# A change to a kernel

A Trainium2 kernel in Tile. Each change is traced through the code before it is run; then its result is given, and at the end why.

## The inputs

From the reference program:

~~~python
D_MODEL = 1024
BATCH = 1
SEQ = 1024
DEPTH = 1
DEC_BATCH = 8
DEC_SEQ = 1
PAST_LEN = 8192
PAGE_SIZE = 128
A_HEADS = 4
A_DK = 128
A_DV = 128
A_KWIDTH = A_HEADS * A_DK
A_WIDTH = A_HEADS * A_DV
CONV_WIDTH = 4
CONV_CH = 2 * A_KWIDTH + A_WIDTH
DELTA_CHUNK = 64
B_GROUPS = 4
B_WIDTH = D_MODEL // 2
B_CHUNK = 128
MEM_LEN = 256
C_HEADS = 4
C_DH = 128
C_WIDTH = C_HEADS * C_DH
N_BRANCH = 3
EPS = 1e-6
SPLIT_SIZES = (A_KWIDTH, A_KWIDTH, A_WIDTH, A_HEADS, A_HEADS, A_WIDTH,
               B_WIDTH, B_WIDTH, B_WIDTH, C_WIDTH, C_WIDTH, N_BRANCH * D_MODEL)
IN_COLS = sum(SPLIT_SIZES)
kernel_name = "hybrid_delta_chunkmlp_memxattn_step"
_first_inputs = setup_inputs
_narrow_inputs = setup_inputs
~~~

The reference program's inputs, by name, type and shape:

~~~text
x_prompt: float32 [1, 1024, 1024]
x_sample: float32 [8, 1, 1024]
cache_mem_k: float32 [1, 8, 256, 4, 128]
cache_mem_v: float32 [1, 8, 256, 4, 128]
state_delta: float32 [1, 8, 4, 128, 128]
state_conv: float32 [1, 8, 3, 1536]
mem_prompt: float32 [1, 256, 1024]
norm_g: float32 [1, 1024]
w_in: float32 [1, 1024, 7688]
conv_w: float32 [1, 4, 1536]
a_log: float32 [1, 4]
dt_bias: float32 [1, 4]
a_norm_g: float32 [1, 128]
ln_v_g: float32 [1, 512]
ln_v_b: float32 [1, 512]
w_spatial: float32 [1, 4, 128, 128]
b_spatial: float32 [1, 4, 128]
mem_norm_g: float32 [1, 1024]
w_mem_kv: float32 [1, 1024, 1024]
w_br_a: float32 [1, 512, 1024]
w_br_b: float32 [1, 512, 1024]
w_br_c: float32 [1, 512, 1024]
b_gate: float32 [1, 3, 1024]
w_out: float32 [1, 1024, 1024]
final_norm_g: float32 [1024]
~~~

## The kernel

This version passes the check below. Parts that the changes do not touch are left out, as marked.

~~~python
from contextlib import ExitStack
import numpy as np
import concourse.bass as bass
import concourse.bacc as bacc
import concourse.tile as tile
from concourse import mybir
from concourse._compat import with_exitstack
from concourse.bass_utils import run_bass_kernel_spmd
from concourse.masks import make_identity
F32 = mybir.dt.float32
F32R = mybir.dt.float32r
I32 = mybir.dt.int32
# ... lines 13 to 16 left out
DRAM = bass.MemoryType.DRAM
P = 128
D = 1024
T = 1024
NB = 8
NT = T + NB
KT = D // P
NW = 344
NS = 3
H = 4
CC = 8
MEM = 256
EPS = 1e-6
DKS = 128 ** -0.5
NEG = -1.0e30
O_Q, O_K, O_V, O_AB, O_AG = 0, 512, 1024, 1536, 1544
O_BU, O_BV, O_BG, O_CQ, O_CG, O_MG = 2056, 2568, 3080, 3592, 4104, 4616
# ... lines 34 to 82 left out
class Streams:
    def __init__(self):
        self.items = []
    def add(self, gen):
        self.items.append([gen, 0])
# ... lines 88 to 96 left out
    def until(self, cond):
        while not cond():
            assert self.items
            self.tick()
@with_exitstack
def tile_mixer_step(ctx: ExitStack, tc: tile.TileContext, a):
    nc = tc.nc
    V, S, G, PE, SP = nc.vector, nc.scalar, nc.gpsimd, nc.tensor, nc.sync
    ctx.enter_context(tc.manual_schedule())
    run = Streams()
    tick = run.tick
    done = set()
    def pool(name, bufs=1, **kw):
        return tc.tile_pool(name=name, bufs=bufs, **kw)
    def scoped(st, name, bufs=1, side="left"):
        return st.enter_context(pool(name, bufs, side=side, reuse_waits="tile"))
    const = ctx.enter_context(pool("const"))
    hst = ExitStack()
    big = scoped(hst, "big", side="right")
    wp = ctx.enter_context(pool("wp", 2))
    sm = ctx.enter_context(pool("sm", 2))
    dr = ctx.enter_context(pool("dr", 1, space=DRAM))
# ... lines 119 to 121 left out
    def tp():
        return ps.tile([P, 512], F32, tag="tp", name="tp", bufs=2)
    def dl():
        return ps.tile([P, 512], F32, tag="dl", name="dl", bufs=4)
    def f32(ap):
        return ap.bitcast(F32)
    def split(hi, lo, src):
        S.copy(out=hi, in_=src)
        V.tensor_tensor(out=lo, in0=src, in1=f32(hi), op=ALU.subtract)
    def rsqrt_ops(out, x, tag):
# ... lines 132 to 136 left out
        for _ in range(3):
            yield V.tensor_tensor(out=t, in0=out, in1=out, op=ALU.mult)
            yield V.scalar_tensor_tensor(out=t, in0=t, scalar=0.5, in1=x, op0=ALU.mult, op1=ALU.mult)
            yield V.scalar_tensor_tensor(
                out=out, in0=t, scalar=1.5, in1=out, op0=ALU.subtract, op1=ALU.mult, reverse0=True
            )
    def rsqrt(out, x, tag):
        for _ in rsqrt_ops(out, x, tag):
            pass
    def rsqrt_slow(out, x, tag, per=4):
        for i, _ in enumerate(rsqrt_ops(out, x, tag)):
            if i % per == per - 1:
                yield
# ... lines 150 to 153 left out
    colv = const.tile([P, 89], F32, name="colv")
    c_bg, c_cw, c_an = 16, 40, 88
    hTh = big.tile([P, KT, NT], F32R, name="hTh")
    hTl = big.tile([P, KT, NT], F32R, name="hTl")
    def transpose(out, in_):
        p = in_.shape[0]
        PE.transpose(out, in_, ident[:p, :p])
# ... lines 161 to 184 stand in the diff
            nk = order[i][3]
            raws[i] = wp.tile([P, KT, P], F32, tag="raw", name="raw", bufs=3)[:, :nk]
            S.dma_start(out=raws[i], in_=order[i][2])
    def w_split(i, slow=True):
        if i < len(order) and i not in splits:
            nk = order[i][3]
            hi = wp.tile([P, KT, P], F32R, tag="whi", name="whi")[:, :nk]
            lo = wp.tile([P, KT, P], F32R, tag="wlo", name="wlo")[:, :nk]
            splits[i] = (hi, lo)
            S.copy(out=hi, in_=raws[i])
# ... lines 195 to 209 stand in the diff
    def mm3(out, wh, wl, rh, rl, nk, ticks=True, ks=None):
        ks = list(range(nk)) if ks is None else ks
        for k in ks:
            for i, (w, r) in enumerate(((wh, rh), (wh, rl), (wl, rh))):
                PE.matmul(out, lhsT=w(k), rhs=r(k), start=(k == 0 and i == 0), stop=(k == nk - 1 and i == 2))
            if ticks and k % 2 == 1:
                tick()
    def h_group(w, n):
        sl = slice(n * NW, (n + 1) * NW)
# ... lines 219 to 226 stand in the diff
        n_t = len(srcs)
        ss = np_.tile([P, n_t], F32, tag="nss", name="nss")
        r = np_.tile([P, n_t], F32, tag="nrs", name="nrs")
        xs = []
        V.memset(ss, 1.0)
        for i, src in enumerate(srcs):
            n = src.shape[0]
            if loaded is None:
                x = np_.tile([P, D], F32, tag="x", name="x")[:n]
# ... lines 236 to 238 left out
            xn = np_.tile([P, D], F32, tag="xn", name="xn", bufs=2)[:n]
            S.activation(out=xn, in_=x, func=AF.Square, accum_out=ss[:n, i:i + 1])
            xs.append((x, n))
            yield
        V.tensor_scalar(out=ss, in0=ss, scalar1=1.0 / D, scalar2=EPS, op0=ALU.mult, op1=ALU.add)
        yield from rsqrt_slow(r, ss, tag, 1)
        for i, (x, n) in enumerate(xs):
            xn = np_.tile([P, D], F32, tag="xn", name="xn", bufs=2)[:n]
# ... lines 247 to 250 left out
            for b in range(2):
# ... lines 252 to 255 left out
                cs = slice(c0 + i * P, c0 + i * P + n)
# ... lines 257 to 266 left out
        SP.dma_start(out=x[:srcs[i].shape[0]], in_=srcs[i])
# ... lines 268 to 270 left out
    SP.dma_start(out=ng_bc, in_=a["norm_g"].partition_broadcast(P))
# ... lines 272 to 277 left out
    SP.dma_start(out=vrow[0:8], in_=a["norm_g"].rearrange("(k p) -> k p", p=P))
    SP.dma_start(out=vrow[8:16], in_=a["mem_norm_g"].rearrange("(k p) -> k p", p=P))
    SP.dma_start(out=vrow[16:40], in_=a["b_gate"].rearrange("b (k p) -> (b k) p", p=P))
    SP.dma_start(out=vrow[40:88], in_=a["conv_w"].rearrange("j (k p) -> (j k) p", p=P))
    SP.dma_start(out=vrow[88:89], in_=a["a_norm_g"].unsqueeze(0))
    scr = np_.tile([24, 1536], F32, name="scr", bufs=1)
    SP.dma_start(out=scr, in_=a["state_conv"].rearrange("b j c -> (b j) c"))
# ... lines 285 to 291 left out
        V.tensor_copy(out=colv, in_=t[:, :89])
# ... lines 293 to 296 left out
        V.tensor_copy(out=scT, in_=t[:, :288].rearrange("p (i n) -> p i n", i=12))
# ... lines 298 to 309 left out
    for _ in n_a:
        pass
    for i in range(2):
        for _ in w_split(i, slow=False):
# ... lines 314 to 318 left out
    ya_d, bv_d, ug_d, yc_d, yb_d = (
        [dr.tile([P, NT], F32, name=f"{n}{h}") for h in range(H)] for n in ("ya", "bv", "ug", "yc", "yb")
    )
    gate_d = {}
    def stage():
        return wp.tile([P, NT], F32, tag="stg", name="stg", bufs=3)
    def bc4(x):
        return x.unsqueeze(2).to_broadcast([P, x.shape[1], P])
# ... lines 327 to 329 left out
    def conv_gen(ti, dstk, raw, key):
# ... lines 331 to 333 left out
        S.copy(out=crow, in_=t[:11, :P])
        cs = slice(ti * P, (ti + 1) * P)
        SP.dma_start(out=a["sc_prompt"][:, cs], in_=crow[0:3])
        SP.dma_start(out=a["sc_sample"][:, 2, cs], in_=crow[3:11])
# ... lines 338 to 341 left out
        V.tensor_scalar(out=d, in0=raw[:, 0:T], scalar1=cw[0], scalar2=None, op0=ALU.mult)
        V.tensor_scalar(out=e, in0=s[:, 0], scalar1=cw[0], scalar2=None, op0=ALU.mult)
# ... lines 344 to 349 left out
        S.activation(out=dstk, in_=dstk, func=AF.Silu)
        done.add(key)
    def qkv_tile(name, h):
        if name == "k":
            kq_t[h] = xp.tile([P, 2, NT], F32, tag="kq", name="kq")
            v_t[h] = xp.tile([P, NT], F32, tag="vt", name="vt")
        ti, dstk = {
            "k": (4 + h, kq_t[h][:, 0]),
            "v": (8 + h, v_t[h]),
            "q": (h, kq_t[h][:, 1]),
        }[name]
        raw = xp.tile([P, 3 + NT], F32, tag="xraw", name="xraw", bufs=2)
        G.memset(raw[:, 0:3], 0.0)
        def evac(n, sl, o):
            S.copy(out=raw[:, 3 + n * NW:3 + (n + 1) * NW], in_=o)
            if n == NS - 1:
                run.add(conv_gen(ti, dstk, raw, (name, h)))
        return evac
    e_k, e_v = qkv_tile("k", 0), qkv_tile("v", 0)
    w_pos[0] = 2
    w2 = [splits.pop(0), splits.pop(1)]
    for n in range(NS):
        last = ("na", 2), ("nb", 2), ("ncc", 2)
        run.until(lambda: last[n] in done)
# ... lines 374 to 380 stand in the diff
    G.affine_select(
        out=mask, in_=mask, pattern=[[1, P]], compare_op=ALU.is_ge, fill=NEG, base=0, channel_multiplier=-1
    )
    ut = dp.tile([P, P], F32, name="ut")
# ... lines 385 to 388 left out
    SP.dma_start(out=al_bc[:, 0], in_=a["a_log"].partition_broadcast(P))
    SP.dma_start(out=al_bc[:, 1], in_=a["dt_bias"].partition_broadcast(P))
# ... lines 391 to 394 left out
    wab = dp.tile([P, KT, 8], F32, name="wab")
    SP.dma_start(out=wab, in_=w_in_v[:, :, O_AB:O_AB + 8])
    wab2 = dp.tile([P, KT, 16], F32R, name="wab2")
    split(wab2[:, :, 0:8], wab2[:, :, 8:16], wab)
    ab = dp.tile([16, 9 * P], F32, tag="r", name="ab")
    G.memset(ab[:, NT:], 0.0)
    beta = dp.tile([P, H, 9], F32, name="beta")
# ... lines 402 to 405 left out
    ekd = dp.tile([P, H, CC], F32, name="ekd")
# ... lines 407 to 409 left out
    for n in range(NS):
        sl = slice(n * NW, (n + 1) * NW)
# ... lines 412 to 417 left out
        S.copy(out=ab[:, sl], in_=o)
    def gates_gen():
        sel = dp.tile([16, 8], F32, name="sel")
        V.tensor_tensor(out=sel, in0=ident[:16, 0:8], in1=ident[:16, 8:16], op=ALU.add)
# ... lines 422 to 426 left out
        V.tensor_copy(out=abt, in_=t[:, :72].rearrange("p (i t h) -> p t h i", i=9, t=2))
        yield
        S.activation(out=beta, in_=abt[:, 0], func=AF.Exp, scale=-1.0)
        z = abt[:, 1]
        V.tensor_tensor(out=z, in0=z, in1=al_bc[:, 1].unsqueeze(2).to_broadcast([P, H, 9]), op=ALU.add)
        e1 = dp.tile([P, H, 9], F32, name="e1")
        V.tensor_scalar(out=e1, in0=z, scalar1=-1.0, scalar2=None, op0=ALU.mult)
        V.tensor_tensor(out=e1, in0=z, in1=e1, op=ALU.min)
        S.activation(out=e1, in_=e1, func=AF.Exp)
        S.activation(out=al_bc[:, 0], in_=al_bc[:, 0], func=AF.Exp)
        yield
        V.tensor_scalar(out=beta, in0=beta, scalar1=1.0, scalar2=None, op0=ALU.add)
        V.reciprocal(out=beta, in_=beta)
        s1 = dp.tile([P, H, 9], F32, name="s1")
        V.tensor_scalar(out=s1, in0=e1, scalar1=2.0, scalar2=None, op0=ALU.add)
        V.reciprocal(out=s1, in_=s1)
        V.tensor_tensor(out=s1, in0=s1, in1=e1, op=ALU.mult)
        s2 = dp.tile([P, H, 9], F32, name="s2")
        V.tensor_tensor(out=s2, in0=s1, in1=s1, op=ALU.mult)
        V.tensor_scalar(out=e1, in0=s2, scalar1=2.0 / 17.0, scalar2=None, op0=ALU.mult)
# ... lines 447 to 451 left out
        V.scalar_tensor_tensor(out=e1, in0=e1, scalar=2.0, in1=s1, op0=ALU.add, op1=ALU.mult)
        V.scalar_tensor_tensor(out=z, in0=z, scalar=0.0, in1=e1, op0=ALU.max, op1=ALU.add)
# ... lines 454 to 457 left out
        V.tensor_copy(out=gp, in_=g[:, :, :CC])
# ... lines 459 to 465 left out
        S.copy(out=gcr, in_=t[:32, 128:256])
        SP.dma_start(out=gcd, in_=gcr)
        sbg = dr.tile([NB, 2, H], F32, name="sbg")
        SP.dma_start(out=sbg[:, 0], in_=beta[:NB, :, 8])
        SP.dma_start(out=sbg[:, 1], in_=g[:NB, :, 8])
        tg = t[:, 32:64].rearrange("p (h c) -> p h c", h=H)
        V.tensor_copy(out=gc, in_=t[:, 0:32].rearrange("p (h c) -> p h c", h=H))
        V.tensor_tensor(out=ekd, in0=tg, in1=gc, op=ALU.subtract)
        S.activation(out=egl, in_=tg, func=AF.Exp)
        S.activation(out=eg, in_=gc, func=AF.Exp)
        S.activation(out=ekd, in_=ekd, func=AF.Exp)
        sbb = dp.tile([P, NB, 2, H], F32, name="sbb")
        SP.dma_start(out=sbb, in_=sbg.rearrange("b t h -> (b t h)").partition_broadcast(P))
        done.add("gates")
        yield 5
        V.tensor_copy(out=bs, in_=sbb[:, :, 0].rearrange("p b h -> p h b"))
        S.activation(out=as_, in_=sbb[:, :, 1].rearrange("p b h -> p h b"), func=AF.Exp)
        done.add("sgates")
    ag_t = {}
    def sample_gen(h):
        kq, vs = kq_s[h]
        ks, qs = kq[:, 0], kq[:, 1]
        st = dp.tile([P, NB, P], F32, tag="st", name="st")
        SP.dma_start(out=st, in_=a["state_delta"][:, h].rearrange("b k v -> k b v"))
        pr = sm.tile([P, 3, NB], F32, tag="pr", name="pr")
        V.tensor_tensor(out=pr[:, 0], in0=ks, in1=ks, op=ALU.mult)
        V.tensor_tensor(out=pr[:, 1], in0=qs, in1=qs, op=ALU.mult)
        V.tensor_tensor(out=pr[:, 2], in0=ks, in1=qs, op=ALU.mult)
# ... lines 494 to 497 left out
        V.tensor_scalar(out=ssn, in0=t[:, 0:24], scalar1=EPS, scalar2=None, op0=ALU.add)
        kqd = sm.tile([P, NB], F32, tag="kqd", name="kqd")
        V.tensor_copy(out=kqd, in_=t[:, 16:24])
# ... lines 501 to 503 left out
        V.tensor_scalar(out=rn[:, 8:16], in0=rn[:, 8:16], scalar1=DKS, scalar2=None, op0=ALU.mult)
        kqn = sm.tile([P, 2, NB], F32, tag="kqn", name="kqn")
        V.tensor_tensor(out=kqn, in0=kq, in1=rn.rearrange("p (t b) -> p t b", t=2), op=ALU.mult)
        V.tensor_tensor(out=kqd, in0=kqd, in1=rn[:, 0:8], op=ALU.mult)
        V.tensor_tensor(out=kqd, in0=kqd, in1=rn[:, 8:16], op=ALU.mult)
# ... lines 509 to 515 left out
        V.tensor_tensor(out=d, in0=r[:, 0], in1=as_[:, h], op=ALU.mult)
        o = sm.tile([P, NB], F32, tag="do", name="do")
        V.tensor_tensor(out=o, in0=r[:, 1], in1=as_[:, h], op=ALU.mult)
        V.tensor_tensor(out=d, in0=vs, in1=d, op=ALU.subtract)
        V.tensor_tensor(out=d, in0=d, in1=bs[:, h], op=ALU.mult)
        yield
        V.tensor_tensor(out=kqd, in0=kqd, in1=d, op=ALU.mult)
        V.tensor_tensor(out=o, in0=o, in1=kqd, op=ALU.add)
        o2 = sm.tile([P, NB], F32, tag="do2", name="do2")
        V.tensor_tensor(out=o2, in0=o, in1=o, op=ALU.mult)
# ... lines 526 to 530 left out
        S.copy(out=drow, in_=t[:NB, P:2 * P])
        V.tensor_scalar(out=o2, in0=t[:, 0:8], scalar1=1.0 / P, scalar2=EPS, op0=ALU.mult, op1=ALU.add)
        dd = dr.tile([NB, P], F32, tag="ddr", name="ddr", bufs=4)
        SP.dma_start(out=dd, in_=drow)
        dbc = dp.tile([P, NB, P], F32, tag="dbc", name="dbc")
        SP.dma_start(out=dbc, in_=dd.rearrange("b v -> (b v)").partition_broadcast(P))
# ... lines 537 to 550 left out
        while ("ag", h) not in done:
            yield
        V.scalar_tensor_tensor(
            out=ag_t[h][:, T:NT], in0=o, scalar=colv[:, c_an:c_an + 1], in1=ag_t[h][:, T:NT], op0=ALU.mult, op1=ALU.mult
        )
        done.add(("sample", h))
    def junk():
        return dp.tile([P, P], F32, tag="junk", name="junk", bufs=2)
    def delta_gen(h):
        while not {("k", h), ("v", h), ("q", h), "gates"} <= done:
            yield
        yield 1
        kq, vt = kq_t[h], v_t[h]
        kqs = sm.tile([P, 2, NB], F32, tag="kqs", name="kqs")
        G.tensor_copy(out=kqs, in_=kq[:, :, T:NT])
        vss = sm.tile([P, NB], F32, tag="vss", name="vss")
        G.tensor_copy(out=vss, in_=vt[:, T:NT])
# ... lines 568 to 573 stand in the diff
        r = dp.tile([P, CC, P], F32, tag="r", name="r")
        ssk = sm.tile([P, CC], F32, tag="ssk", name="ssk")
        cj = sm.tile([P, CC], F32, tag="cj", name="cj")
        ck = sm.tile([P, CC], F32, tag="ck", name="ck")
        nk = sm.tile([P, CC], F32, tag="nk", name="nk")
        halves = [slice(0, 4), slice(4, 8)]
        kt = []
        for cs in halves:
            t = dl().rearrange("p (c n) -> p c n", c=4)
            kt.append(t)
# ... lines 584 to 607 stand in the diff
            )
            if c % 4 == 3:
# ... lines 610 to 622 stand in the diff
            sl = slice(c * P, (c + 1) * P)
            PE.matmul(t, lhsT=kq[:, 0, sl], rhs=kq[:, :, sl], start=True, stop=True)
            V.scalar_tensor_tensor(
                out=LA[:, :, c], in0=t, scalar=cj[:, c:c + 1],
                in1=E[:, c].unsqueeze(1).to_broadcast([P, 2, P]), op0=ALU.mult, op1=ALU.mult,
# ... lines 628 to 632 left out
        ld = dr.tile([CC, 4, 32, 32], F32, tag="ld", name="ld", bufs=2)
        for b in range(4):
            SP.dma_start(out=ld[:, b].rearrange("c j i -> j c i"), in_=LA[bsl[b], 0, :, bsl[b]])
        Lt = dp.tile([P, 32, 32], F32, tag="E", name="Lt")
        ldv = ld.rearrange("c b j i -> (c b) j i")
        for q in range(4):
            SP.dma_start(out=Lt[bsl[q]], in_=ldv)
        X = dp.tile([P, 8, 32], F32, tag="X", name="X")
# ... lines 641 to 662 stand in the diff
            V.tensor_tensor(
                out=tm,
                in0=X[:, 0:m, j:j + 1].to_broadcast([P, m, n]),
                in1=Lt[:, j:j + 1, j + 1:32].to_broadcast([P, m, n]),
                op=ALU.mult,
            )
            V.tensor_tensor(out=X[:, 0:m, j + 1:32], in0=X[:, 0:m, j + 1:32], in1=tm, op=ALU.subtract)
            if j % 2 == 1:
                yield
        ud = dr.tile([CC, 4, 8, 4, 32], F32, tag="ud", name="ud", bufs=2)
        udv = ud.rearrange("c b m q i -> (c b) q m i")
        for q in range(4):
# ... lines 675 to 681 stand in the diff
        V.transpose(out=TA[b1, :, b1], in_=U[b1, :, b1])
        yield 1
        pn = dp.tile([P, CC, 32], F32, tag="pn", name="pn")
        t1 = dl()[:, :256].rearrange("p (c n) -> p c n", c=CC)
        t2 = dl()[:, :256].rearrange("p (c n) -> p c n", c=CC)
        for c in range(CC):
            PE.matmul(t1[b1, c], lhsT=LA[b0, 0, c, b1], rhs=TA[b0, c, b0], start=True, stop=True)
            PE.matmul(t2[b3, c], lhsT=LA[b2, 0, c, b3], rhs=T2[b2, c], start=True, stop=True)
# ... lines 690 to 692 left out
        t3 = dl()[:, :512].rearrange("p (t c n) -> p t c n", t=2, c=CC)
        t4 = dl()[:, :256].rearrange("p (c n) -> p c n", c=CC)
        for c in range(CC):
            PE.matmul(t3[b1, 0, c], lhsT=U[b1, c, b1], rhs=pn[b1, c], start=True, stop=True)
            PE.matmul(t4[b2, c], lhsT=pn[b3, c], rhs=U[b3, c, b3], start=True, stop=True)
            PE.matmul(t3[b0, 1, c], lhsT=pn[b1, c], rhs=U[b1, c, b1], start=True, stop=True)
        V.tensor_copy(out=TA[b1, :, b0], in_=t3[b1, 0])
        S.copy(out=U[b2, :, b3], in_=t4[b2])
        S.copy(out=U[b0, :, b1], in_=t3[b0, 1])
# ... lines 702 to 704 left out
        t1 = dl().rearrange("p (c n) -> p c n", c=CC)
# ... lines 706 to 751 left out
        V.tensor_scalar(out=ms, in0=ms, scalar1=1.0 / P, scalar2=EPS, op0=ALU.mult, op1=ALU.add)
        ro = sm.tile([P, CC], F32, tag="ro", name="ro")
        yield from rsqrt_slow(ro, ms, "ro")
        V.tensor_tensor(out=ro, in0=ro, in1=rq, op=ALU.mult)
        V.tensor_tensor(out=o_t, in0=o_t, in1=bc4(ro), op=ALU.mult)
        while ("ag", h) not in done:
            yield
        yield 1
        for half in range(2):
            t = dl()
            for c in range(4):
                transpose(t[:, c * P:(c + 1) * P], o_t[:, half * 4 + c])
            sl = slice(half * 512, half * 512 + 512)
            V.scalar_tensor_tensor(
                out=ag_t[h][:, sl], in0=t, scalar=colv[:, c_an:c_an + 1], in1=ag_t[h][:, sl], op0=ALU.mult, op1=ALU.mult
            )
            yield
        while ("sample", h) not in done:
            yield
        SP.dma_start(out=ya_d[h], in_=ag_t[h])
        done.add(("delta", h))
    def delta_all():
# ... lines 774 to 841 stand in the diff
    SP.dma_start(out=mg_bc, in_=a["mem_norm_g"].partition_broadcast(P))
    run.add(
# ... lines 844 to 850 stand in the diff
    SP.dma_start(out=ws00[:, 0], in_=a["w_spatial"][:, 0, 0].partition_broadcast(NB))
    SP.dma_start(out=ws00[:, 1], in_=a["b_spatial"][:, 0].partition_broadcast(NB))
    bsp = bp.tile([P, H, P], F32, name="bsp")
    SP.dma_start(out=bsp, in_=a["b_spatial"].rearrange("g t -> (g t)").partition_broadcast(P))
    ln_bc = bp.tile([P, 2, 512], F32, name="ln_bc")
    SP.dma_start(out=ln_bc[:, 0], in_=a["ln_v_g"].partition_broadcast(P))
    SP.dma_start(out=ln_bc[:, 1], in_=a["ln_v_b"].partition_broadcast(P))
    wsT = bp.tile([P, H, P], F32, name="wsT")
    for g_ in range(H):
        G.affine_select(
            out=wsr[:, g_], in_=wsr[:, g_], pattern=[[-1, P]], compare_op=ALU.is_ge, fill=0.0, base=0,
            channel_multiplier=1,
        )
    def b_gen():
        yield 4
        t = tp().rearrange("p (g n) -> p g n", g=H)
        for g_ in range(H):
            transpose(t[:, g_], wsr[:, g_])
        S.copy(out=wsT, in_=t)
        yield
        vn = []
        def b_load(i):
            n = P if i < 8 else NB
            bt = bp.tile([P, H, P], F32, tag="bt", name="bt", bufs=2)[:, :, :n]
# ... lines 875 to 913 left out
        for g_ in range(H):
            ug = bp.tile([P, NT], F32, tag="ug", name="ug")
            SP.dma_start(out=ug, in_=ug_d[g_])
            yield 4
            cs = slice(g_ * P, (g_ + 1) * P)
            for half in range(2):
                t = tp().rearrange("p (c n) -> p c n", c=4)
                for c in range(4):
                    PE.matmul(t[:, c], lhsT=vn[half * 4 + c][:, cs], rhs=wsT[:, g_], start=True, stop=True)
                sl = slice(half * 512, half * 512 + 512)
                s = bp.tile([P, 512], F32, tag="sp", name="sp")
                V.tensor_tensor(
                    out=s.rearrange("p (c n) -> p c n", c=4), in0=t,
                    in1=bsp[:, g_].unsqueeze(1).to_broadcast([P, 4, P]), op=ALU.add,
                )
                V.tensor_tensor(out=ug[:, sl], in0=ug[:, sl], in1=s, op=ALU.mult)
                yield 1
            t = tp()
            transpose(t[:, :NB], sv[:, g_])
            V.tensor_tensor(out=ug[:, T:NT], in0=t[:, :NB], in1=ug[:, T:NT], op=ALU.mult)
            SP.dma_start(out=yb_d[g_], in_=ug)
            yield
# ... lines 936 to 965 stand in the diff
        V.tensor_scalar(out=mx, in0=mx, scalar1=DKS, scalar2=None, op0=ALU.mult)
        return mx
    def sm_exp(p, s, mx):
        su = sm.tile([P, 1], F32, tag="sum", name="sum", bufs=3)[: s.shape[0]]
        S.activation(out=p, in_=s, func=AF.Exp, bias=mx, scale=DKS, accum_out=su)
        return su
    def sm_norm(p, su):
        V.reciprocal(out=su, in_=su)
        V.tensor_scalar(out=p, in0=p, scalar1=su, scalar2=None, op0=ALU.mult)
    q_t, y_t = {}, {}
    def cache_load(src, h, hb):
        t = cp.tile([P, 4, 2, P], F32, tag="kv", name="kvt", bufs=3)
# ... lines 978 to 982 left out
    def csample_gen(h):
        kts = [cache_load(a["cache_mem_k"], h, 0), cache_load(a["cache_mem_k"], h, 1)]
        while ("cq", h) not in done:
            yield
        qsm = q_t[h][2]
        t = tp()
# ... lines 989 to 1046 left out
    def att_gen(h):
        qh, ql, _ = q_t[h]
        pth, ptl, tt = {}, {}, {}
        pq = {}
        for i in range(CC + 2):
# ... lines 1052 to 1061 left out
            if i >= 2:
# ... lines 1063 to 1070 left out
                sl = slice(jj * P, jj * P + P)
                split(pth[half][:, :, sl], ptl[half][:, :, sl], t)
            yield
            if i in (5, 9):
# ... lines 1075 to 1078 left out
                o = dl()
                mm3(
                    o, lambda m: vh[:, m, h], lambda m: vl[:, m, h],
# ... lines 1082 to 1084 left out
                sl = slice(half * 512, half * 512 + 512)
                V.tensor_tensor(out=yf[:, sl], in0=o, in1=yf[:, sl], op=ALU.mult)
                yield
        while ("csample", h) not in done:
            yield
        SP.dma_start(out=yc_d[h], in_=y_t[h])
        done.add(("att", h))
    def cq(h):
        qh = cp.tile([P, NT], F32R, tag="qh", name="qh")
        ql = cp.tile([P, NT], F32R, tag="ql", name="ql")
        qsm = sm.tile([P, NB], F32, tag="qsm", name="qsm")
        q_t[h] = (qh, ql, qsm)
        def evac(n, sl, o):
            split(qh[:, sl], ql[:, sl], o)
            if n == NS - 1:
# ... lines 1100 to 1106 stand in the diff
        def evac(n, sl, o):
            S.activation(out=yf[:, sl], in_=o, func=AF.Silu)
            if n:
# ... lines 1110 to 1134 stand in the diff
        for k in range(H):
            raw = stage()
            SP.dma_start(out=raw, in_=src[k])
            hi = yp.tile([P, NT], F32R, tag=f"yh{k}", name=f"yh{k}")
            lo = yp.tile([P, NT], F32R, tag=f"yl{k}", name=f"yl{k}")
            hs.append(hi)
            ls.append(lo)
            yield 3
            S.copy(out=hi, in_=raw)
            yield
# ... lines 1145 to 1158 stand in the diff
            mm3(o, lambda k: w[0][:, k], lambda k: w[1][:, k], lambda k: yh[k][:, sl], lambda k: yl[k][:, sl], H)
            if br == 0:
                V.tensor_tensor(out=merged[:, f, sl], in0=o, in1=sg[:, sl], op=ALU.mult)
# ... lines 1162 to 1199 stand in the diff
    def m_split(i):
        mh = op1.tile([P, KT, P], F32R, tag="mh", name="mh", bufs=2)
        ml = op1.tile([P, KT, P], F32R, tag="ml", name="ml", bufs=2)
        split(mh, ml, merged[:, :, i * P:(i + 1) * P])
        m_hl[i] = (mh, ml)
    def finish(i, o, xr, n):
        for j in range(2):
# ... lines 1207 to 1227 stand in the diff
        o = [dl(), dl()]
# ... lines 1229 to 1237 stand in the diff
        run.add(finish(i, o, xr, P))
        if i == CC - 2:
            xs_ = x_again(srcs[8], NB)
# ... lines 1241 to 1253 stand in the diff
            for j in range(2):
                t = tp()[:NB]
                PE.matmul(t, lhsT=sel8, rhs=s16[:, j * 512:j * 512 + 512], start=True, stop=True)
                o.append(t)
            run.add(finish(8, o, xs_, NB))
    run.until(lambda: not run.items)
    mst.close()
def kernel(**inputs):
# ... lines 1262 to 1264 left out
    for name, shape in _INS:
        aps[name] = nc.dram_tensor(name, list(shape), F32, kind="ExternalInput").ap()
        arrays[name] = np.asarray(inputs[name]).reshape(shape)
    for name, shape in _OUTS:
        aps[name] = nc.dram_tensor(name, list(shape), F32, kind="ExternalOutput").ap()
# ... lines 1270 to 1273 left out
    return tuple(res[name].reshape(shape) for (name, _), shape in zip(_OUTS, _OUT_SHAPES))
~~~

## The check

Each version is built for the chip and then run in the instruction-level simulator with its race detector on. The run must end, and the outputs must be finite and agree with the reference within bounds. A version can fail by a data race, a semaphore race, a deadlock, NaN or inf, wrong values, a read of memory that it has not written, or a refusal by the build. The simulator fills memory that was never written with NaN and refuses most reads of bytes that still belong to an earlier tile. Tile gives a tile its slot at its first write; tiles of one tag take their slots in the order in which the code first writes them, while other ready work may be reordered; a deadlock over slots is found when the kernel is built. The race detector takes semaphore waits and drains, with what follows from them, as order. Queue order serves between TensorE's matmuls and transposes, except in the row-tile case below; on another engine it does not order a compute instruction's write after an earlier compute instruction's read, whatever the distance. It also counts as data races, when nothing orders them, two engines on one PSUM bank and 32-partition quadrant, reads included; two matmuls from different row tiles of one tiling mode into one bank and quadrant; and two Pool instructions in which different Q7 cores both read or both write the same 16 partitions, the cores being counted from each operand's start partition. A wait on an engine's compute instruction covers its earlier compute instructions. Most reads of SBUF or PSUM bytes last written under another tensor's name are refused, padding included.

## Change 1, to the kernel above

~~~diff
--- before.py
+++ after.py
@@ -161,24 +161,43 @@
     w_in_v = a["w_in"].rearrange("(k p) n -> p k n", p=P)
     w_kv_v = a["w_mem_kv"].rearrange("(k p) n -> p k n", p=P)
     w_br_v = [a[n].rearrange("(k p) n -> p k n", p=P) for n in ("w_br_a", "w_br_b", "w_br_c")]
-    N_GA, N_GC = 3, 3
-    order = []
-    def w_in_tiles(*cols):
-        order.extend(("in", c, w_in_v[:, :, c:c + P], KT) for c in cols)
     gate_col = [(br, f) for br in (0, 2, 1) for f in range(KT)]
-    w_in_tiles(O_K, O_V, O_Q, O_AG, O_BV, O_BV + P, O_BV + 2 * P)
-    w_in_tiles(O_K + P, O_V + P, O_Q + P, O_AG + P, O_BV + 3 * P, O_BG, O_BU)
-    w_in_tiles(O_K + 2 * P, O_V + 2 * P, O_Q + 2 * P, O_AG + 2 * P, O_BG + P, O_BU + P, O_BG + 2 * P, O_BU + 2 * P)
-    w_in_tiles(O_K + 3 * P, O_V + 3 * P, O_Q + 3 * P, O_AG + 3 * P, O_BG + 3 * P, O_BU + 3 * P)
-    w_in_tiles(*[O_MG + br * D + f * P for br, f in gate_col[:N_GA]])
-    order.extend(("kv", j, w_kv_v[:, :, j * P:(j + 1) * P], KT) for j in range(8))
+    n_gate = [0]
+    def gates(n):
+        n_gate[0] += n
+        return [("gate", i) for i in range(n_gate[0] - n, n_gate[0])]
+    plan_a = [
+        [("k", 0), ("v", 0), ("q", 0), ("ag", 0), ("bv", 0), ("bv", 1), ("bv", 2)],
+        [("k", 1), ("v", 1), ("q", 1), ("ag", 1), ("bv", 3), ("bg", 0), ("bu", 0)] + gates(1),
+        [("k", 2), ("v", 2), ("q", 2), ("ag", 2), ("bg", 1), ("bu", 1), ("bg", 2), ("bu", 2)],
+        [("k", 3), ("v", 3), ("q", 3), ("ag", 3), ("bg", 3), ("bu", 3)] + gates(5),
+    ]
+    plan_c = [("kv", 0), ("kv", 1)] + gates(1) + [("kv", 2), ("kv", 3), ("kv", 4), ("kv", 5)] + gates(1)
+    plan_c += [("kv", 6), ("kv", 7)] + gates(1)
     for h in range(H):
-        w_in_tiles(O_CQ + h * P, O_CG + h * P)
-    w_in_tiles(*[O_MG + br * D + f * P for br, f in gate_col[N_GA:N_GA + N_GC]])
-    for i, (br, f) in enumerate(gate_col):
-        if i >= N_GA + N_GC:
-            w_in_tiles(O_MG + br * D + f * P)
-        order.append(("br", (br, f), w_br_v[br][:, :, f * P:(f + 1) * P], H))
+        plan_c += [("cq", h)] + gates(1) + [("cg", h)]
+    plan_c += gates(2)
+    plan_m = []
+    for i in range(3 * KT):
+        if i >= n_gate[0]:
+            plan_m.append(("gate", i))
+        plan_m.append(("br", i))
+    assert plan_m[-6:] == [(n, i) for i in (21, 22, 23) for n in ("gate", "br")]
+    plan_m[-6:] = [("gate", 21), ("gate", 22), ("gate", 23), ("br", 21), ("br", 22), ("br", 23)]
+    col0 = dict(k=O_K, v=O_V, q=O_Q, ag=O_AG, bv=O_BV, bg=O_BG, bu=O_BU, cq=O_CQ, cg=O_CG)
+    def w_of(kind, i):
+        if kind == "kv":
+            return w_kv_v[:, :, i * P:(i + 1) * P], KT
+        if kind == "br":
+            br, f = gate_col[i]
+            return w_br_v[br][:, :, f * P:(f + 1) * P], H
+        if kind == "gate":
+            br, f = gate_col[i]
+            c = O_MG + br * D + f * P
+        else:
+            c = col0[kind] + i * P
+        return w_in_v[:, :, c:c + P], KT
+    order = [(k, i) + w_of(k, i) for k, i in sum(plan_a, []) + plan_c + plan_m]
     raws, splits, w_pos = {}, {}, [0]
     def w_load(i):
         if i < len(order) and i not in raws:
@@ -195,15 +214,15 @@
             if slow:
                 yield
             V.tensor_tensor(out=lo, in0=raws[i], in1=f32(hi), op=ALU.subtract)
-    def w_next(kind, key):
+    def w_next(*key):
         i = w_pos[0]
         w_pos[0] += 1
-        assert order[i][:2] == (kind, key), (order[i][:2], kind, key)
+        assert order[i][:2] == key
         w_load(i + 2)
         for _ in w_split(i, slow=False):
             pass
         def ahead():
-            yield 1
+            yield
             yield from w_split(i + 1)
         run.add(ahead())
         return splits.pop(i)
@@ -219,8 +238,8 @@
         o = pj()[:, :NW]
         mm3(o, lambda k: w[0][:, k], lambda k: w[1][:, k], lambda k: hTh[:, k, sl], lambda k: hTl[:, k, sl], KT)
         return sl, o
-    def project(col, evac):
-        w = w_next("in", col)
+    def project(kind, i, evac):
+        w = w_next(kind, i)
         for n in range(NS):
             evac(n, *h_group(w, n))
     def norm_gen(np_, srcs, g_bc, dst_h, dst_l, c0, tag, loaded=None):
@@ -374,7 +393,7 @@
         for w, ev in zip(w2, (e_k, e_v)):
             ev(n, *h_group(w, n))
     nst.close()
-    project(O_Q, qkv_tile("q", 0))
+    project("q", 0, qkv_tile("q", 0))
     dp = scoped(dst, "dp")
     mask = dp.tile([P, P], F32, name="mask")
     G.memset(mask, 0.0)
@@ -568,6 +587,7 @@
         kq_s[h] = (kqs, vss)
         gcb = dp.tile([P, CC, P], F32, tag="gcb", name="gcb")
         SP.dma_start(out=gcb, in_=gcd[h * CC:(h + 1) * CC].rearrange("c i -> (c i)").partition_broadcast(P))
+        E = dp.tile([P, CC, P], F32, tag="E", name="E")
         ss = sm.tile([P, 2, CC], F32, tag="ss", name="ss")
         Kg = dp.tile([P, CC, P], F32, tag="Kg", name="Kg")
         kd = dp.tile([P, CC, P], F32, tag="kd", name="kd")
@@ -584,24 +604,11 @@
             for c in range(4):
                 cc = cs.start + c
                 transpose(t[:, c], kq[:, 0, cc * P:(cc + 1) * P])
+            for c in range(4):
+                cc = cs.start + c
                 S.activation(out=junk(), in_=t[:, c], func=AF.Square, accum_out=ss[:, 0, cc:cc + 1])
-                if c == 1:
-                    yield
             V.tensor_tensor(out=Kg[:, cs], in0=t, in1=bc4(eg[:, h, cs]), op=ALU.mult)
-            yield
-        yield
-        V.tensor_scalar(out=ssk, in0=ss[:, 0], scalar1=EPS, scalar2=None, op0=ALU.add)
-        V.reciprocal(out=cj, in_=ssk)
-        V.tensor_tensor(out=cj, in0=cj, in1=beta[:, h, :CC], op=ALU.mult)
-        V.tensor_tensor(out=ck, in0=cj, in1=ekd[:, h], op=ALU.mult)
-        yield
-        for cs, t in zip(halves, kt):
-            V.tensor_tensor(out=kd[:, cs], in0=t, in1=bc4(ck[:, cs]), op=ALU.mult)
-            yield
-        yield from rsqrt_slow(nk, ssk, "nk")
-        V.tensor_tensor(out=nk, in0=nk, in1=ssk, op=ALU.mult)
-        run.add(sample_gen(h))
-        E = dp.tile([P, CC, P], F32, tag="E", name="E")
+            yield 1
         for c in range(CC):
             V.scalar_tensor_tensor(
                 out=E[:, c], in0=gcb[:, c], scalar=gc[:, h, c:c + 1], in1=mask, op0=ALU.subtract, op1=ALU.add
@@ -610,13 +617,11 @@
                 yield
         S.activation(out=E, in_=E, func=AF.Exp)
         S.activation(out=gcb, in_=gcb, func=AF.Exp)
-        for cs in halves:
-            t = dl().rearrange("p (c n) -> p c n", c=4)
-            for c in range(4):
-                cc = cs.start + c
-                transpose(t[:, c], vt[:, cc * P:(cc + 1) * P])
-            V.tensor_tensor(out=r[:, cs], in0=t, in1=bc4(nk[:, cs]), op=ALU.mult)
-            yield
+        V.tensor_scalar(out=ssk, in0=ss[:, 0], scalar1=EPS, scalar2=None, op0=ALU.add)
+        V.reciprocal(out=cj, in_=ssk)
+        V.tensor_tensor(out=cj, in0=cj, in1=beta[:, h, :CC], op=ALU.mult)
+        V.tensor_tensor(out=ck, in0=cj, in1=ekd[:, h], op=ALU.mult)
+        yield
         LA = dp.tile([P, 2, CC, P], F32, tag="LA", name="LA")
         for c in range(CC):
             t = dl()[:, :256].rearrange("p (t i) -> p t i", t=2)
@@ -641,22 +646,37 @@
         G.memset(X, 0.0)
         for q in range(4):
             G.memset(X[bsl[q]].rearrange("p m i -> p (m i)")[:, q:256:36], 1.0)
+        for cs, t in zip(halves, kt):
+            V.tensor_tensor(out=kd[:, cs], in0=t, in1=bc4(ck[:, cs]), op=ALU.mult)
+            yield
+        yield from rsqrt_slow(nk, ssk, "nk")
+        V.tensor_tensor(out=nk, in0=nk, in1=ssk, op=ALU.mult)
+        run.add(sample_gen(h))
+        for cs in halves:
+            t = dl().rearrange("p (c n) -> p c n", c=4)
+            for c in range(4):
+                cc = cs.start + c
+                transpose(t[:, c], vt[:, cc * P:(cc + 1) * P])
+            V.tensor_tensor(out=r[:, cs], in0=t, in1=bc4(nk[:, cs]), op=ALU.mult)
+            yield
         qg = kq[:, 1, :T].rearrange("p (c i) -> p c i", c=CC)
         for cs in halves:
             t = dl().rearrange("p (c n) -> p c n", c=4)
             for c in range(4):
                 cc = cs.start + c
                 transpose(t[:, c], qg[:, cc])
+            for c in range(4):
+                cc = cs.start + c
                 S.activation(out=junk(), in_=t[:, c], func=AF.Square, accum_out=ss[:, 1, cc:cc + 1])
-            yield
+            yield 1
         V.tensor_tensor(out=gcb, in0=qg, in1=gcb, op=ALU.mult)
-        yield 1
+        yield
         ssq = sm.tile([P, CC], F32, tag="ssq", name="ssq")
         V.tensor_scalar(out=ssq, in0=ss[:, 1], scalar1=EPS, scalar2=None, op0=ALU.add)
         rq = sm.tile([P, CC], F32, tag="rq", name="rq")
         yield from rsqrt_slow(rq, ssq, "rq")
         V.tensor_scalar(out=rq, in0=rq, scalar1=DKS, scalar2=None, op0=ALU.mult)
-        yield 3
+        yield 2
         for j in range(31):
             m, n = j // 4 + 1, 31 - j
             tm = dp.tile([P, 256], F32, tag="itmp", name="itmp", bufs=2)[:, :m * n].rearrange("p (m n) -> p m n", m=m)
@@ -675,7 +695,7 @@
             SP.dma_start(out=udv[:, q], in_=X[bsl[q]])
         for b in range(4):
             SP.dma_start(out=U[bsl[b], :, bsl[b]], in_=ud[:, b].rearrange("c m q i -> (m q) c i"))
-        yield 8
+        yield 11
         T2 = dp.tile([P, CC, 32], F32, tag="T2", name="T2")
         V.transpose(out=TA[b0, :, b0], in_=U[b0, :, b0])
         V.transpose(out=T2[b2], in_=U[b2, :, b2])
@@ -774,68 +794,49 @@
         yield from gates_gen()
         for h in range(H):
             yield from delta_gen(h)
-    def f_ag(h):
-        t = dp.tile([P, NT], F32, tag="agt", name="agt", bufs=2)
-        ag_t[h] = t
-        project(O_AG + h * P, lambda n, sl, o: S.activation(out=t[:, sl], in_=o, func=AF.Silu))
-        done.add(("ag", h))
-    def f_bv(g_):
-        t = stage()
-        project(O_BV + g_ * P, lambda n, sl, o: S.copy(out=t[:, sl], in_=o))
-        SP.dma_start(out=bv_d[g_], in_=t)
-    def f_ug(g_):
-        t = stage()
-        project(O_BG + g_ * P, lambda n, sl, o: S.activation(out=t[:, sl], in_=o, func=AF.Silu))
-        project(
-            O_BU + g_ * P,
-            lambda n, sl, o: V.tensor_tensor(out=t[:, sl], in0=o, in1=t[:, sl], op=ALU.mult),
-        )
-        SP.dma_start(out=ug_d[g_], in_=t)
     def gate_tile(i, t):
         br, f = gate_col[i]
         b = c_bg + br * 8 + f
-        project(
-            O_MG + br * D + f * P,
-            lambda n, sl, o: S.activation(out=t[:, sl], in_=o, func=AF.Sigmoid, bias=colv[:, b:b + 1]),
-        )
-    def f_gate(i):
-        t = stage()
-        gate_tile(i, t)
-        gate_d[i] = dr.tile([P, NT], F32, name=f"gate{i}")
-        SP.dma_start(out=gate_d[i], in_=t)
-    def qkv_head(h):
-        project(O_K + h * P, qkv_tile("k", h))
-        project(O_V + h * P, qkv_tile("v", h))
-        project(O_Q + h * P, qkv_tile("q", h))
+        project("gate", i, lambda n, sl, o: S.activation(out=t[:, sl], in_=o, func=AF.Sigmoid, bias=colv[:, b:b + 1]))
+    ug_t = {}
+    def job(kind, i):
+        if kind in ("k", "v", "q"):
+            project(kind, i, qkv_tile(kind, i))
+        elif kind == "ag":
+            t = dp.tile([P, NT], F32, tag="agt", name="agt", bufs=2)
+            ag_t[i] = t
+            project(kind, i, lambda n, sl, o: S.activation(out=t[:, sl], in_=o, func=AF.Silu))
+            done.add(("ag", i))
+        elif kind == "bv":
+            t = stage()
+            project(kind, i, lambda n, sl, o: S.copy(out=t[:, sl], in_=o))
+            SP.dma_start(out=bv_d[i], in_=t)
+        elif kind == "bg":
+            t = ug_t[i] = stage()
+            project(kind, i, lambda n, sl, o: S.activation(out=t[:, sl], in_=o, func=AF.Silu))
+        elif kind == "bu":
+            t = ug_t.pop(i)
+            project(kind, i, lambda n, sl, o: V.tensor_tensor(out=t[:, sl], in0=o, in1=t[:, sl], op=ALU.mult))
+            SP.dma_start(out=ug_d[i], in_=t)
+        elif kind == "gate":
+            t = stage()
+            gate_tile(i, t)
+            gate_d[i] = dr.tile([P, NT], F32, name=f"gate{i}")
+            SP.dma_start(out=gate_d[i], in_=t)
     run.add(delta_all())
-    f_ag(0)
-    f_bv(0)
-    f_bv(1)
-    f_bv(2)
-    qkv_head(1)
-    f_ag(1)
-    f_bv(3)
-    f_ug(0)
-    qkv_head(2)
-    f_ag(2)
-    f_ug(1)
-    f_ug(2)
-    qkv_head(3)
-    f_ag(3)
-    f_ug(3)
-    for i in range(N_GA):
-        f_gate(i)
+    for kind, i in sum(plan_a, [])[3:]:
+        job(kind, i)
     run.until(lambda: ("delta", 3) in done)
     dst.close()
     xst.close()
     cst = ExitStack()
-    kvp = scoped(cst, "kvp")
+    kvp = scoped(cst, "kvp", side="right")
     kTh = kvp.tile([P, H, MEM], F32R, name="kTh")
     kTl = kvp.tile([P, H, MEM], F32R, name="kTl")
     vh = kvp.tile([P, 2, H, P], F32R, name="vh")
     vl = kvp.tile([P, 2, H, P], F32R, name="vl")
     kst = ExitStack()
-    mnp = scoped(kst, "memkv", 2)
+    mnp = scoped(kst, "memkv", 2, side="right")
     memTh = mnp.tile([P, KT, MEM], F32R, name="memTh", bufs=1)
     memTl = mnp.tile([P, KT, MEM], F32R, name="memTl", bufs=1)
     mg_bc = mnp.tile([P, D], F32, name="mg_bc", bufs=1)
@@ -844,7 +845,7 @@
         norm_gen(mnp, [a["mem_prompt"][i * P:(i + 1) * P] for i in range(2)], mg_bc, memTh, memTl, 0, "mem")
     )
     bst = ExitStack()
-    bp = scoped(bst, "bp", side="right")
+    bp = scoped(bst, "bp")
     wsr = bp.tile([P, H, P], F32, tag="sp", name="wsr")
     SP.dma_start(out=wsr, in_=a["w_spatial"].rearrange("g t s -> t g s"))
     ws00 = bp.tile([NB, 2, H], F32, name="ws00")
@@ -936,30 +937,32 @@
         done.add("b")
     run.add(b_gen())
     run.until(lambda: ("mem", 1) in done)
-    for j in range(8):
+    def kv_gen(j, kv):
+        if j < H:
+            split(kTh[:, j], kTl[:, j], kv)
+        yield
+        t = tp()[:, :MEM].rearrange("p (m n) -> p m n", m=2)
+        for m in range(2):
+            transpose(t[:, m], kv[:, m * P:(m + 1) * P])
+        row = mnp.tile([P, 2, P], F32, tag="kvrow", name="kvrow")
+        S.copy(out=row, in_=t)
+        out = a["mk_prompt"][:, j] if j < H else a["mv_prompt"][:, j - H]
+        SP.dma_start(out=out.rearrange("(m p) d -> p m d", p=P), in_=row)
+        if j >= H:
+            split(vh[:, :, j - H], vl[:, :, j - H], row)
+        done.add(("kv", j))
+    def kv_job(j):
         w = w_next("kv", j)
         o = pj()[:, :MEM]
         mm3(o, lambda k: w[0][:, k], lambda k: w[1][:, k], lambda k: memTh[:, k], lambda k: memTl[:, k], KT)
         kv = mnp.tile([P, MEM], F32, tag="kvT", name="kvT")
         S.copy(out=kv, in_=o)
-        def kv_gen(j, kv):
-            if j < H:
-                split(kTh[:, j], kTl[:, j], kv)
-            yield
-            t = tp()[:, :MEM].rearrange("p (m n) -> p m n", m=2)
-            for m in range(2):
-                transpose(t[:, m], kv[:, m * P:(m + 1) * P])
-            row = mnp.tile([P, 2, P], F32, tag="kvrow", name="kvrow")
-            S.copy(out=row, in_=t)
-            out = a["mk_prompt"][:, j] if j < H else a["mv_prompt"][:, j - H]
-            SP.dma_start(out=out.rearrange("(m p) d -> p m d", p=P), in_=row)
-            if j >= H:
-                split(vh[:, :, j - H], vl[:, :, j - H], row)
-            done.add(("kv", j))
         run.add(kv_gen(j, kv))
+    for kind, i in plan_c[:11]:
+        (kv_job if kind == "kv" else lambda i: job("gate", i))(i)
     run.until(lambda: ("kv", 7) in done)
     kst.close()
-    cp = scoped(cst, "cp")
+    cp = scoped(cst, "cp", side="right")
     def sm_max(s, n):
         mx = sm.tile([P, 1], F32, tag="mx", name="mx", bufs=3)[:n]
         V.tensor_reduce(out=mx, in_=s, axis=AX.X, op=ALU.max, negate=True)
@@ -1100,7 +1103,7 @@
                 S.copy(out=qsm, in_=o[:, NW - NB:])
                 done.add(("cq", h))
                 run.add(att_gen(h))
-        project(O_CQ + h * P, evac)
+        project("cq", h, evac)
     def cg(h):
         yf = stage()
         y_t[h] = yf
@@ -1110,25 +1113,13 @@
                 done.add(("cg", h, n - 1))
             if n == NS - 1:
                 done.add(("cg", h))
-        project(O_CG + h * P, evac)
+        project("cg", h, evac)
     def csample_all():
         for h in range(H):
             yield from csample_gen(h)
     run.add(csample_all())
-    for h in range(H):
-        cq(h)
-        cg(h)
-    for i in range(N_GA, N_GA + N_GC):
-        f_gate(i)
-    run.until(lambda: {("att", 3), "b"} <= done)
-    bst.close()
-    cst.close()
     mst = ExitStack()
-    mp = scoped(mst, "mp")
-    merged = mp.tile([P, KT, NT], F32, name="merged")
-    yab = scoped(hst, "yab", side="right")
-    ycst = ExitStack()
-    ycp = scoped(ycst, "ycp")
+    y1p = y1 = None
     y_hl = {}
     def load_y(yp, src, br):
         hs, ls = [], []
@@ -1145,14 +1136,32 @@
             V.tensor_tensor(out=lo, in0=raw, in1=f32(hi), op=ALU.subtract)
             yield
         y_hl[br] = (hs, ls)
+    for kind, i in plan_c[11:]:
+        if y1p is None and "b" in done:
+            bst.close()
+            y1p = scoped(mst, "y1p")
+            run.add(load_y(y1p, ya_d, 0))
+        {"cq": cq, "cg": cg, "gate": lambda i: job("gate", i)}[kind](i)
+    run.until(lambda: {("att", 3), "b"} <= done)
+    if y1p is None:
+        bst.close()
+        y1p = scoped(mst, "y1p")
+        run.add(load_y(y1p, ya_d, 0))
+    cst.close()
+    mp = scoped(mst, "mp")
+    merged = mp.tile([P, KT, NT], F32, name="merged")
+    y2st = ExitStack()
+    y2p = scoped(y2st, "y2p", side="right")
+    sgs = {}
     def gate_load(i):
-        t = stage()
-        SP.dma_start(out=t, in_=gate_d[i])
-        return t
-    def merge(i, sg):
+        if i in gate_d and i not in sgs:
+            sgs[i] = stage()
+            SP.dma_start(out=sgs[i], in_=gate_d[i])
+    def merge(i):
         br, f = gate_col[i]
-        w = w_next("br", (br, f))
+        w = w_next("br", i)
         yh, yl = y_hl[br]
+        sg = sgs.pop(i)
         for n in range(NS):
             sl = slice(n * NW, (n + 1) * NW)
             o = dl()[:, :NW]
@@ -1162,38 +1171,48 @@
             else:
                 V.tensor_tensor(out=sg[:, sl], in0=o, in1=sg[:, sl], op=ALU.mult)
                 V.tensor_tensor(out=merged[:, f, sl], in0=merged[:, f, sl], in1=sg[:, sl], op=ALU.add)
-    for _ in load_y(yab, ya_d, 0):
-        pass
-    for i in range(3 * KT):
+    wo_v = a["w_out"].rearrange("(k p) n -> p k n", p=P)
+    wo = {}
+    def wo_gen(p, ks):
+        for k in ks:
+            raw = op1.tile([P, D], F32, tag="wor", name="wor")
+            SP.dma_start(out=raw, in_=wo_v[:, k])
+            hi = p.tile([P, D], F32R, name=f"woh{k}", bufs=1)
+            lo = p.tile([P, D], F32R, name=f"wol{k}", bufs=1)
+            wo[k] = (hi, lo)
+            yield 3
+            S.copy(out=hi, in_=raw)
+            yield
+            V.tensor_tensor(out=lo, in0=raw, in1=f32(hi), op=ALU.subtract)
+            yield
+        done.add(("wo", ks[-1]))
+    run.until(lambda: 0 in y_hl)
+    op = None
+    for n_, (kind, i) in enumerate(plan_m):
+        if kind == "gate":
+            sgs[i] = stage()
+            gate_tile(i, sgs[i])
+            continue
         if i == 0:
-            run.add(load_y(ycp, yc_d, 2))
+            run.add(load_y(y2p, yc_d, 2))
+        if i == KT:
+            run.until(lambda: 2 in y_hl)
+            run.add(load_y(y1p, yb_d, 1))
         if i == 2 * KT:
             run.until(lambda: 1 in y_hl)
-            ycst.close()
-            op1 = scoped(mst, "op1")
-        if i == KT:
-            run.until(lambda: 2 in y_hl)
-            run.add(load_y(yab, yb_d, 1))
-        if i in gate_d:
-            sg = gate_load(i)
-        else:
-            sg = stage()
-            gate_tile(i, sg)
-        merge(i, sg)
-    hst.close()
-    op = ctx.enter_context(pool("op", 2, side="right", reuse_waits="tile"))
+            y2st.close()
+            op1 = scoped(mst, "op1", 2)
+            run.add(wo_gen(op1, [0]))
+        if i == 3 * KT - 3:
+            hst.close()
+            op = ctx.enter_context(pool("op", 2, side="right", reuse_waits="tile"))
+            run.until(lambda: ("wo", 0) in done)
+            run.add(wo_gen(op, list(range(1, KT))))
+        gate_load(i)
+        gate_load(i + 1)
+        merge(i)
     fg_bc = op.tile([P, D], F32, name="fg_bc", bufs=1)
     SP.dma_start(out=fg_bc, in_=a["final_norm_g"].partition_broadcast(P))
-    wo_v = a["w_out"].rearrange("(k p) n -> p k n", p=P)
-    woh, wol = [], []
-    for k in range(KT):
-        raw = wp.tile([P, KT, P], F32, tag="raw", name="raw", bufs=3).rearrange("p k n -> p (k n)")
-        SP.dma_start(out=raw, in_=wo_v[:, k])
-        hi = op.tile([P, D], F32R, name=f"woh{k}", bufs=1)
-        lo = op.tile([P, D], F32R, name=f"wol{k}", bufs=1)
-        split(hi, lo, raw)
-        woh.append(hi)
-        wol.append(lo)
     sel8 = op.tile([16, NB], F32, name="sel8", bufs=1)
     V.tensor_tensor(out=sel8, in0=ident[:16, 0:8], in1=ident[:16, 8:16], op=ALU.add)
     m_hl = {}
@@ -1207,21 +1226,22 @@
             cs = slice(j * 512, j * 512 + 512)
             V.tensor_tensor(out=xr[:, cs], in0=o[j], in1=xr[:, cs], op=ALU.add)
         yield
-        yo = op.tile([P, D], F32, tag="yo", name="yo")[:n]
+        yo = op1.tile([P, D], F32, tag="wor", name="junk")[:n]
         ss = sm.tile([P, 1], F32, tag="fss", name="fss")[:n]
         S.activation(out=yo, in_=xr, func=AF.Square, accum_out=ss)
         yield
         V.tensor_scalar(out=ss, in0=ss, scalar1=1.0 / D, scalar2=EPS, op0=ALU.mult, op1=ALU.add)
         r = sm.tile([P, 1], F32, tag="frs", name="frs")[:n]
         yield from rsqrt_slow(r, ss, "n")
-        V.scalar_tensor_tensor(out=yo, in0=xr, scalar=r, in1=fg_bc[:n], op0=ALU.mult, op1=ALU.mult)
-        SP.dma_start(out=a["y_prompt"][i * P:(i + 1) * P] if i < 8 else a["y_sample"], in_=yo)
+        V.scalar_tensor_tensor(out=xr, in0=xr, scalar=r, in1=fg_bc[:n], op0=ALU.mult, op1=ALU.mult)
+        SP.dma_start(out=a["y_prompt"][i * P:(i + 1) * P] if i < 8 else a["y_sample"], in_=xr)
         done.add(("out", i))
     def x_again(src, n):
-        xr = op.tile([P, D], F32, tag="xr", name="xr")[:n]
+        xr = stage()[:n, :D]
         SP.dma_start(out=xr, in_=src)
         return xr
     m_split(0)
+    run.until(lambda: KT - 1 in wo)
     for i in range(CC):
         xr = x_again(srcs[i], P)
         mh, ml = m_hl.pop(i)
@@ -1229,9 +1249,9 @@
         for k in range(KT):
             for j in range(2):
                 cs = slice(j * 512, j * 512 + 512)
-                PE.matmul(o[j], lhsT=mh[:, k], rhs=woh[k][:, cs], start=(k == 0), stop=False)
-                PE.matmul(o[j], lhsT=mh[:, k], rhs=wol[k][:, cs], start=False, stop=False)
-                PE.matmul(o[j], lhsT=ml[:, k], rhs=woh[k][:, cs], start=False, stop=(k == KT - 1))
+                PE.matmul(o[j], lhsT=mh[:, k], rhs=wo[k][0][:, cs], start=(k == 0), stop=False)
+                PE.matmul(o[j], lhsT=mh[:, k], rhs=wo[k][1][:, cs], start=False, stop=False)
+                PE.matmul(o[j], lhsT=ml[:, k], rhs=wo[k][0][:, cs], start=False, stop=(k == KT - 1))
             tick()
             if k == 2 and i + 1 < CC:
                 m_split(i + 1)
@@ -1241,13 +1261,13 @@
             ms_ = op.tile([P, KT, 16], F32R, name="msamp", bufs=1)
             split(ms_[:, :, 0:8], ms_[:, :, 8:16], merged[:, :, T:NT])
             o = []
-            s16 = op.tile([16, D], F32, name="s16", bufs=1)
+            s16 = op1.tile([P, D], F32, tag="wor", name="s16")[:16]
             for j in range(2):
                 cs = slice(j * 512, j * 512 + 512)
                 t = pj()[:16]
                 for k in range(KT):
-                    PE.matmul(t, lhsT=ms_[:, k], rhs=woh[k][:, cs], start=(k == 0), stop=False)
-                    PE.matmul(t, lhsT=ms_[:, k], rhs=wol[k][:, cs], start=False, stop=(k == KT - 1))
+                    PE.matmul(t, lhsT=ms_[:, k], rhs=wo[k][0][:, cs], start=(k == 0), stop=False)
+                    PE.matmul(t, lhsT=ms_[:, k], rhs=wo[k][1][:, cs], start=False, stop=(k == KT - 1))
                     if k % 3 == 2:
                         tick()
                 S.copy(out=s16[:, cs], in_=t)
~~~

### Trace

1. The diff, hunk by hunk.
 - Lists `plan_a`, `plan_c`, `plan_m` replace `w_in_tiles`; `order` is built from them.
 - `w_next(*key)`; `ahead` yields plainly; `project(kind, i, evac)`.
 - `delta_gen`: `E` is written earlier; squares follow all four transposes; the `kd`, `nk`, `r` work and `run.add(sample_gen(h))` move behind the LA loop and the X memsets; some yields change.
 - `job` replaces the `f_*` helpers, and more gates go through `stage()` and `gate_d`.
 - `kvp`, `memkv`, `cp` move right; `bp` moves left; `kv_job` is mixed with gates.
 - `y1p` (left) opens in the attention phase; `y2p` is on the right; merge gates are prefetched.
 - `w_out` is split by `wo_gen` into `op1` (k=0) and `op` (k=1..7), with `raw` under tag "wor".
 - Tail: junk and `s16` use "wor"; `xr` uses `stage()` and is normalised in place.

2. Do the weight order and the calls agree? Gate indices come out as 0; 1..5; 6; 7; 8; 9..12; 13, 14, so `n_gate[0]` is 15. `plan_c[:11]` is kv0, kv1, gate, kv2..5, gate, kv6, kv7, gate: 2+1+4+1+2+1 = 11. The head consumes k0, v0 by `w_pos[0] = 2`, then q0 by `project("q", 0, ...)`, and the loop starts at `[3:]`. `plan_m` has br0..14, then gate/br pairs from 15, with its last six as three gates then three brs. `order[i][:2] == key` compares two pairs. It agrees throughout.

3. Is the earlier split in `ahead` safe? It writes whi/wlo for i+1, two slots, so it takes the slot of i-1, whose matmuls were all traced before `w_next(i)`. "raw" has three slots and holds i, i+1, i+2. Closed.

4. PSUM tag "dl", `bufs=4`. `kt` holds two tiles, and `V.tensor_tensor(out=kd[:, cs], in0=t, ...)` now reads them after the LA loop, which calls `dl()` eight times. Would the third of those calls wait on `kt[0]`, whose last reader is a later Vector instruction? Live counts: kt 2; LA c=0: 3, c=1: 4 at most; c=2 needs one slot, and c=0's reader `out=LA[:, :, c]` is earlier in the program, so its slot is released. c=7 is the same. Slots are given at first write, so a tile can take any released slot and the two remaining ones serve the loop. Only a fixed rotation would close a cycle, and nothing printed imposes one. The previous head's sample work is over, since `("sample", h)` is awaited before the delta ends. After `kd` the kt slots are freed and `r` uses two. Closed on a free-slot reading, but this is the riskiest count in the delta.

5. Reordered operands in `delta_gen`. LA reads `cj` and `E`: `cj` comes from `ssk` and `beta` after both square groups, and `E` from `gcb`, `gc`, `mask`, then Exp. `ck` is written before `kd`, `nk` before `r`. Tag "E" is E then Lt, as before; E's new early write waits on the previous head's Lt, whose loop is already traced. `gcb` gets its Exp before `out=gcb, in0=qg`. Four transposes then four squares in one bank: Tile orders the PE and ScalarE accesses, and the PSUM page of the Trainium skill treats bank by quadrant as the unit. Nothing is read unwritten.

6. Pool stacks. Right: big, kvp, memkv (closed), cp; `cst.close()` removes cp and kvp, then y2p sits over big and closes at i=16, before `hst.close()` at i=21. Left: bp closes, then y1p, mp, op1. Every close takes the top. Is `hTh` needed after i=21? Gates 21, 22, 23 are projected before br 21. No later reader.

7. Space. Merge: big 2·8·1032·4 = 66048, y1p 8·4128 = 33024, merged 33024, y2p 33024. The old version held the same four sizes (big, yab, merged, ycp) beside the same const, wp and sm, so the sum is unchanged. After y2p closes: op1 = mh 8192 + ml 8192 + wor 8192 + woh0/wol0 8192 = 32768, below 33024. op = 14·4096 = 57344, fg_bc 4096, msamp 512, sel8 32: 61984, below big's 66048. For y1p in place of bp: bp's printed tiles and the vn that all heads read (8·2048) give 16384+2048+2048+4096+2048+4096+4128+32 = 34880 or more, above 33024. It fits.

8. Tag "stg", three slots. Merge i=0: sgs 0 and 1 plus one `load_y` raw is three. At i=1, sgs 1 and 2 plus raw; slot 0 was freed by merge 0. Middle, i=8: `run.until(lambda: 2 in y_hl)` runs with only sgs 8 alive, then raws for br 1. i=15: its own gate. Last: gates 21..23 take three, and `load_y` ended before i=16. The tail has xr tiles and `xs_` in three slots where "xr" formerly had two. In the attention phase a gate, y_t of one or two heads and a raw may meet; each gate adds twelve ticks for att to advance, but the lines of `csample_gen` and part of `att_gen` are left out, so the count cannot be completed.

9. Are y tiles overwritten while read? `load_y(y1p, yb_d, 1)` reuses yh/yl at i=8, after the br 0 merges 0..7; y2p closes after 8..15. ya_d is complete at `("delta", 3)`, yc_d at att 3, yb_d at "b". Closed.

10. `run.until(lambda: KT - 1 in wo)`: `wo[k] = (hi, lo)` is set before `yield 3`, the copy and the subtract. Could the k=7 matmul be traced before its operands are written? In the i=0 loop k=0..6 each call `tick()`, seven ticks. The generator needs about four ticks to the copy and one or two to `lo`. The tick body is left out, but a per-item countdown fits `items.append([gen, 0])`. k=0 is finished, since `("wo", 0)` is awaited before the second `wo_gen` is added, and k=1..6 are finished, since one generator runs them in sequence. The margin is thin but positive.

11. Tag "wor", two slots: a junk tile lives for one Square; `s16` covers 16 partitions, both halves written before the `sel8` matmul. `xr` is read elementwise in place by VectorE, then stored; the next user waits on that DMA through Tile. `xr` is loaded over exactly `[:n, :D]`, so no padding is read. Legal operands.

12. Forecast: no certain fault was found. The riskiest new access is the late `kd` read of `kt`, closed by the LA reader `out=LA[:, :, c]` that frees two slots in turn; next is the k=7 `wo` tile, closed by seven ticks. The residual danger is a slot deadlock, in "dl" or "stg". A pass is expected.

Verdict before the run: it passes the check (chance of passing: 70 in 100).

### Result

The version passed the check.

## Why change 1 passed

A near version was refused by the build:

~~~text
ValueError: Not enough space for pool "op" with 80.53125 kb per partition, max_allocated=0 in MemoryType.SB. There was 66.5625 kb per partition left
  Pool allocated at kernel.py:1208
  line 1291, in kernel: tile_mixer_step(tc, aps)
~~~

From that version to this one:

~~~diff
--- before.py
+++ after.py
@@ -1227,5 +1227,5 @@
             V.tensor_tensor(out=xr[:, cs], in0=o[j], in1=xr[:, cs], op=ALU.add)
         yield
-        yo = op.tile([P, D], F32, tag="yo", name="yo")[:n]
+        yo = op1.tile([P, D], F32, tag="wor", name="junk")[:n]
         ss = sm.tile([P, 1], F32, tag="fss", name="fss")[:n]
         S.activation(out=yo, in_=xr, func=AF.Square, accum_out=ss)
@@ -1234,9 +1234,9 @@
         r = sm.tile([P, 1], F32, tag="frs", name="frs")[:n]
         yield from rsqrt_slow(r, ss, "n")
-        V.scalar_tensor_tensor(out=yo, in0=xr, scalar=r, in1=fg_bc[:n], op0=ALU.mult, op1=ALU.mult)
-        SP.dma_start(out=a["y_prompt"][i * P:(i + 1) * P] if i < 8 else a["y_sample"], in_=yo)
+        V.scalar_tensor_tensor(out=xr, in0=xr, scalar=r, in1=fg_bc[:n], op0=ALU.mult, op1=ALU.mult)
+        SP.dma_start(out=a["y_prompt"][i * P:(i + 1) * P] if i < 8 else a["y_sample"], in_=xr)
         done.add(("out", i))
     def x_again(src, n):
-        xr = op.tile([P, D], F32, tag="xr", name="xr")[:n]
+        xr = stage()[:n, :D]
         SP.dma_start(out=xr, in_=src)
         return xr
@@ -1262,5 +1262,5 @@
             split(ms_[:, :, 0:8], ms_[:, :, 8:16], merged[:, :, T:NT])
             o = []
-            s16 = op.tile([16, D], F32, name="s16", bufs=1)
+            s16 = op1.tile([P, D], F32, tag="wor", name="s16")[:16]
             for j in range(2):
                 cs = slice(j * 512, j * 512 + 512)
~~~

The place where the near version broke is the pool `op`, opened after `hst.close()`. It must fit while `op1` still holds `merged`'s halves, `woh0`, `wol0` and "wor". The rule comes from the message: a pool's per-partition total must fit what is left, here 66.5625 kb.

In this version `op` holds 14 `woh`/`wol` tiles of 4096 bytes (57344), `fg_bc` 4096, `msamp` 512 and `sel8` 32. That is 61984 bytes, or 60.53125 KiB.

The near version also kept `yo` (two buffers, 8192), `xr` (two, 8192) and `s16` (4096) there. That adds 20480 bytes, 20 KiB, and gives exactly the 80.53125 kb refused.

The lines that differ put these tiles into slots that already exist: `yo = op1.tile([P, D], F32, tag="wor", name="junk")[:n]`, `xr = stage()[:n, :D]` and `s16 = op1.tile([P, D], F32, tag="wor", name="s16")[:16]`. "wor" is sized by `raw` in `wo_gen`, and "stg" has three slots of NT columns, so no pool grows.

The sharing is sound. The junk tile serves one Square, both halves of `s16` are written before the `sel8` matmul, and the normalised row is written in place in `xr` and stored from there.

On a chip. No chip run of this version is shown, and a pass in the simulator leaves that open.

The trace in hindsight. The forecast was right. Step 7 decided it: its 61984 bytes for `op` recount exactly, and 61984 + 20480 = 82464 bytes is the message's 80.53125 kb. The room was 66.5625 kb, 68160 bytes, so about 6 KiB remained.

Step 4 rested on a guess about slot choice, step 8 on left-out lines for the attention phase, and step 10 on the left-out tick body. The pass settles these for this build: no slot deadlock in "dl" or "stg", and no unwritten `wo` tile read.

Step 12 ranked the `kt` slots as the main risk; the near version broke on space instead.

To carry over. When a change keeps more tiles resident in a pool opened late, add up that pool in bytes against the room its predecessors leave, and check whether scratch tiles can share tags whose slots already exist and whose earlier readers are finished.
